# A change to a kernel

A Trainium2 kernel in Tile. Each change is traced through the code before it is run; then its result is given, and at the end why.

## The reference

~~~python
import math
import jax, jax.numpy as jnp
from jax import lax
import numpy as np
D_MODEL = 1024
BATCH = 1
SEQ = 1024
DEPTH = 1
S5_WIDTH = D_MODEL // 2
S5_GROUP = 16
S5_GROUPS = S5_WIDTH // S5_GROUP
S5_STATE = 64
ATTN_HEADS = 8
HEAD_DIM = 64
ATTN_WIDTH = ATTN_HEADS * HEAD_DIM
Q_BLOCK = 128
FFN_HIDDEN = int(math.ceil(8 * D_MODEL / 3 / 256)) * 256
N_ADA = 6
RMS_EPS = 1e-6
IN_SIZES = (S5_WIDTH, ATTN_WIDTH, ATTN_WIDTH, ATTN_WIDTH, D_MODEL, D_MODEL)
IN_SPLITS = tuple(int(s) for s in np.cumsum(IN_SIZES)[:-1])
IN_WIDTH = int(sum(IN_SIZES))
kernel_name = "hybrid_s5_stickbreaking_adaln_block"
def rmsnorm(x, g):
    xf = x.astype(jnp.float32)
    xf = xf * lax.rsqrt(jnp.mean(xf * xf, axis=-1, keepdims=True) + RMS_EPS)
    return (xf * g.astype(jnp.float32)).astype(x.dtype)
def modulate(h, shift, scale):
    return h * (1.0 + scale) + shift
def _linear_recurrence(e1, e2):
    a1, b1 = e1
    a2, b2 = e2
    return a2 * a1, a2 * b1 + b2
def s5_branch(u, lam_re, lam_im, log_dt, b_re, b_im, c_re, c_im, d_skip, w_glu, b_glu):
    bsz, seq, _ = u.shape
    uf = u.astype(jnp.float32).reshape(bsz, seq, S5_GROUPS, S5_GROUP)
    lam = lax.complex(lam_re.astype(jnp.float32), lam_im.astype(jnp.float32))
    dt = jnp.exp(log_dt.astype(jnp.float32))[:, None]
    lam_bar = jnp.exp(lam * dt)
    b = lax.complex(b_re.astype(jnp.float32), b_im.astype(jnp.float32))
    b_bar = ((lam_bar - 1.0) / lam)[..., None] * b
    bu = jnp.einsum('btgi,gpi->btgp', uf.astype(jnp.complex64), b_bar)
    a = jnp.broadcast_to(lam_bar, bu.shape)
    _, states = lax.associative_scan(_linear_recurrence, (a, bu), axis=1)
    cmat = lax.complex(c_re.astype(jnp.float32), c_im.astype(jnp.float32))
    y = jnp.einsum('btgp,gip->btgi', states, cmat).real + d_skip.astype(jnp.float32) * uf
    y = jax.nn.gelu(y.reshape(bsz, seq, S5_WIDTH))
    y = y * jax.nn.sigmoid(y @ w_glu.astype(jnp.float32) + b_glu.astype(jnp.float32))
    return y.astype(u.dtype)
def stick_breaking_attention(q, k, v):
    bsz, seq, _ = q.shape
    n_blocks = seq // Q_BLOCK
    scale = 1.0 / math.sqrt(HEAD_DIM)
    qh = q.astype(jnp.float32).reshape(bsz, n_blocks, Q_BLOCK, ATTN_HEADS, HEAD_DIM)
    qh = qh.transpose(1, 0, 3, 2, 4)
    kh = k.astype(jnp.float32).reshape(bsz, seq, ATTN_HEADS, HEAD_DIM).transpose(0, 2, 1, 3)
    vh = v.astype(jnp.float32).reshape(bsz, seq, ATTN_HEADS, HEAD_DIM).transpose(0, 2, 1, 3)
    starts = jnp.arange(n_blocks, dtype=jnp.int32) * Q_BLOCK
    key_pos = jnp.arange(seq, dtype=jnp.int32)[None, :]
    def one_block(args):
        qb, t0 = args
        z = jnp.einsum('bhqd,bhkd->bhqk', qb, kh) * scale
        q_pos = t0 + jnp.arange(Q_BLOCK, dtype=jnp.int32)[:, None]
        mask = key_pos < q_pos
        log_not = jnp.where(mask, jax.nn.log_sigmoid(-z), 0.0)
        suffix = lax.cumsum(log_not, axis=3, reverse=True) - log_not
        weights = jnp.where(mask, jnp.exp(jax.nn.log_sigmoid(z) + suffix), 0.0)
        return jnp.einsum('bhqk,bhkd->bhqd', weights, vh)
    out = lax.map(one_block, (qh, starts))
    out = out.transpose(1, 0, 3, 2, 4).reshape(bsz, seq, ATTN_WIDTH)
    return out.astype(q.dtype)
def setup_inputs(seed: int = 0) -> dict:
    key = jax.random.key(seed)
    ks = jax.random.split(key, 26)
    f32 = jnp.float32
    D, L, G, P, GS = D_MODEL, DEPTH, S5_GROUPS, S5_STATE, S5_GROUP
    def nrm(k, shape, s):
        return jax.random.normal(k, shape, f32) * s
    return {
        "x": nrm(ks[0], (BATCH, SEQ, D), 1.0),
        "c": nrm(ks[1], (BATCH, D), 1.0),
        "w_ada": nrm(ks[2], (L, D, N_ADA * D), 0.1 * D ** -0.5),
        "b_ada": nrm(ks[3], (L, N_ADA * D), 0.1),
        "norm1_g": 1.0 + nrm(ks[4], (L, D), 0.01),
        "w_in": nrm(ks[5], (L, D, IN_WIDTH), D ** -0.5),
        "lam_re": -0.5 + nrm(ks[6], (L, G, P), 0.01),
        "lam_im": jnp.pi * jnp.arange(P, dtype=f32)[None, None, :] + nrm(ks[7], (L, G, P), 0.01),
        "log_dt": jax.random.uniform(ks[8], (L, G), f32, math.log(1e-3), math.log(1e-1)),
        "b_re": nrm(ks[9], (L, G, P, GS), (2.0 * GS) ** -0.5),
        "b_im": nrm(ks[10], (L, G, P, GS), (2.0 * GS) ** -0.5),
        "c_re": nrm(ks[11], (L, G, GS, P), (2.0 * P) ** -0.5),
        "c_im": nrm(ks[12], (L, G, GS, P), (2.0 * P) ** -0.5),
        "d_skip": nrm(ks[13], (L, G, GS), 1.0),
        "w_glu": nrm(ks[14], (L, S5_WIDTH, S5_WIDTH), S5_WIDTH ** -0.5),
        "b_glu": nrm(ks[15], (L, S5_WIDTH), 0.02),
        "w_a": nrm(ks[16], (L, S5_WIDTH, D), S5_WIDTH ** -0.5),
        "w_b": nrm(ks[17], (L, ATTN_WIDTH, D), ATTN_WIDTH ** -0.5),
        "w_o": nrm(ks[18], (L, D, D), D ** -0.5),
        "norm2_g": 1.0 + nrm(ks[19], (L, D), 0.01),
        "w_ffn_gate": nrm(ks[20], (L, D, FFN_HIDDEN), D ** -0.5),
        "w_ffn_up": nrm(ks[21], (L, D, FFN_HIDDEN), D ** -0.5),
        "w_ffn_down": nrm(ks[22], (L, FFN_HIDDEN, D), FFN_HIDDEN ** -0.5),
        "norm_f_g": 1.0 + nrm(ks[23], (D,), 0.01),
    }
def reference(x, c, w_ada, b_ada, norm1_g, w_in, lam_re, lam_im, log_dt, b_re, b_im, c_re, c_im,
              d_skip, w_glu, b_glu, w_a, w_b, w_o, norm2_g, w_ffn_gate, w_ffn_up, w_ffn_down, norm_f_g):
    cond = jax.nn.silu(c)
    for l in range(DEPTH):
        mod = (cond @ w_ada[l] + b_ada[l])[:, None, :]
        sh1, sc1, g1, sh2, sc2, g2 = jnp.split(mod, N_ADA, axis=-1)
        h = modulate(rmsnorm(x, norm1_g[l]), sh1, sc1)
        proj = h @ w_in[l]
        u, q, k, v, gate_a, gate_b = jnp.split(proj, IN_SPLITS, axis=-1)
        y_a = s5_branch(u, lam_re[l], lam_im[l], log_dt[l], b_re[l], b_im[l], c_re[l], c_im[l],
                        d_skip[l], w_glu[l], b_glu[l]) @ w_a[l]
        y_b = stick_breaking_attention(q, k, v) @ w_b[l]
        merged = (jax.nn.sigmoid(gate_a) * y_a + jax.nn.sigmoid(gate_b) * y_b) @ w_o[l]
        x = x + g1 * merged
        h = modulate(rmsnorm(x, norm2_g[l]), sh2, sc2)
        ffn = (jax.nn.silu(h @ w_ffn_gate[l]) * (h @ w_ffn_up[l])) @ w_ffn_down[l]
        x = x + g2 * ffn
    return rmsnorm(x, norm_f_g)
_drawn_inputs = setup_inputs
def setup_inputs(seed=0):
    import zlib
    import numpy as np
    out = dict(_drawn_inputs(seed))
    spreads = {}
    factors = {'norm1_g': 8.0,
     'lam_re': 64.0,
     'lam_im': 64.0,
     'log_dt': 64.0,
     'b_re': 64.0,
     'b_im': 64.0,
     'c_re': 64.0,
     'c_im': 64.0,
     'd_skip': 2.8,
     'w_glu': 8.0,
     'b_glu': 64.0,
     'norm2_g': 32.291,
     'norm_f_g': 32.829}
    for name, (base, spread) in spreads.items():
        noise = np.random.default_rng([zlib.crc32(name.encode()), seed]).standard_normal(out[name].shape)
        drawn = base * np.exp(spread * noise) if base else spread * noise
        out[name] = __import__('jax').numpy.asarray(drawn.astype(out[name].dtype))
    for name, factor in factors.items():
        out[name] = (out[name] * factor).astype(out[name].dtype)
    return out
~~~

## The kernel

This version passes the check below. Parts that the changes do not touch are left out, as marked.

~~~python
import math
from contextlib import ExitStack
import concourse.bass as bass
import concourse.tile as tile
from concourse import mybir
from concourse._compat import with_exitstack
from concourse.masks import make_identity
F32 = mybir.dt.float32
F32R = mybir.dt.float32r
I32 = mybir.dt.int32
AF = mybir.ActivationFunctionType
ALU = mybir.AluOpType
PSUM = bass.MemoryType.PSUM
# ... lines 14 to 22 left out
class S5:
    def __init__(self, tc, pool, work, psum, ident, lam_reT, lam_imT, log_dtT, b_re, b_im, c_re, c_im, d_skip):
        self.tc, self.nc = tc, tc.nc
        self.pool, self.work, self.psum, self.ident = pool, work, psum, ident
# ... lines 27 to 60 left out
        nc, pool, work = self.nc, self.pool, self.work
# ... lines 62 to 67 left out
        dt, ar, th, n, r = (tmp() for _ in range(5))
# ... lines 69 to 95 left out
        s2 = an
        self.wr = wr = pool.tile([128, 16, 8], F32, name="wr")
# ... lines 98 to 101 left out
        s2, cn, sn = s2[:, :, 0], wr[:, :, 0], wi[:, :, 0]
# ... lines 103 to 159 left out
        self.C = pool.tile([128, 32, 16], F32, name="C")
# ... lines 161 to 172 left out
        ps = self.psum.tile([128, 512], F32, name="s5a")
# ... lines 174 to 176 left out
        nc, pool, work = self.nc, self.pool, self.work
        v, gp = nc.vector, nc.gpsimd
# ... lines 179 to 181 left out
        tn = work.tile([128, 4, 128], F32, name="tn", bufs=2)
# ... lines 183 to 244 left out
    def run(self, m, tabs, u_src, y_dst):
        nc, work = self.nc, self.work
        v = nc.vector
        tc_, tn, inj, o, tz = tabs
# ... lines 249 to 252 left out
        ps = []
# ... lines 254 to 262 left out
        gr = self.scr([4, 128])
# ... lines 264 to 275 left out
        h = work.tile([128, 4, 2, 128], F32, name="h")
        nc.gpsimd.memset(h[:, :, :, 0:1], 0.0)
        a, b = slice(0, 127), slice(1, 128)
        gp = nc.gpsimd.tensor_tensor
        tt(m1[:, :, a], gr[:, :, a], tc_[:, :, a], ALU.mult)
        tt(m2[:, :, a], gi[:, :, a], tn[:, :, a], ALU.mult)
        m3 = self.scr([4, 128])
        m4 = self.scr([4, 128])
        gp(m3[:, :, a], gi[:, :, a], tc_[:, :, a], ALU.mult)
        gp(m4[:, :, a], gr[:, :, a], tn[:, :, a], ALU.mult)
        for g in range(2):
            q = slice(64 * g, 64 * g + 64)
            tt(h[0:64, :, g, b], m1[q, :, a], m2[q, :, a], ALU.subtract)
            tt(h[64:128, :, g, b], m3[q, :, a], m4[q, :, a], ALU.add)
        y = work.tile([128, 8, 128], F32, name="y")
        for hf in range(2):
            p = self.psum.tile([128, 512], F32, name="s5a")
# ... lines 293 to 299 left out
        for j in range(8):
            eng = nc.sync if j % 2 else nc.scalar
            eng.dma_start(out=y_dst.rearrange("(g i) j c -> j i g c", i=16)[j], in_=y[16 * j:16 * j + 16])
P = 128
KT = 8
MASKED = -1.0e30
PRODUCTS = ((0, 0), (0, 1), (1, 0))
class Block:
    def __init__(self, tc, ins, out):
        self.tc, self.nc = tc, tc.nc
        self.i, self.out = ins, out
        self.turn = 0
    def pool(self, name, bufs=1, space=None, side="left"):
# ... lines 313 to 327 stand in the diff
        (lo_eng or nc.vector).tensor_tensor(l, st, h.bitcast(F32), ALU.subtract)
        return h, l
    def rstd(self, pool, ss, n):
        nc = self.nc
        v = pool.tile([P, n], F32, name="rv")
# ... lines 333 to 339 stand in the diff
            nc.vector.tensor_tensor(a, a, v, ALU.mult)
# ... lines 341 to 346 stand in the diff
        make_identity(nc, self.ident)
        self.identr = const.tile([P, P], F32R, name="identr")
        nc.vector.tensor_copy(self.identr, self.ident)
        mask = const.tile([P, P], F32, name="mask")
# ... lines 351 to 353 left out
        self.maskr = const.tile([P, P], F32R, name="maskr")
        nc.vector.tensor_copy(self.maskr, mask)
        self.ones = const.tile([P, 1], F32, name="ones")
        nc.vector.memset(self.ones, 1.0)
        rows = const.tile([P, P], F32, name="rows")
        ld = const.tile([16, 2], F32, name="ld")
# ... lines 360 to 364 left out
        for a, n, k in ((48, "norm1_g", 8), (56, "norm2_g", 8), (64, "b_ada", 48), (112, "b_glu", 4)):
            nc.scalar.dma_start(out=rows[a:a + k], in_=i[n].rearrange("o (k p) -> (o k) p", p=P))
        self.cols = const.tile([P, P], F32, name="cols")
        ps = self.mm.tile([P, 512], F32, name="mm")
        nc.tensor.transpose(ps[:, 0:P], rows, self.ident)
        nc.vector.tensor_copy(self.cols, ps[:, 0:P])
# ... lines 371 to 421 stand in the diff
        n = kts * 3
        j = 0
        for k in range(kts):
            for a, b in PRODUCTS:
                self.nc.tensor.matmul(ps, lhsT=w[a][:, k], rhs=act[h][:, b, k], start=(j == 0), stop=(j == n - 1))
# ... lines 427 to 445 stand in the diff
            for t in range(KT):
                ps = self.mm.tile([P, 512], F32, name="mm")
                j = 0
                for k in range(KT):
                    for a, b in PRODUCTS:
                        nc.tensor.matmul(ps[:, 0:256], lhsT=self.hT[t // 4][:, a, k, P * (t % 4):P * (t % 4) + P],
# ... lines 452 to 480 stand in the diff
            s = slice(512 * h, 512 * h + 512)
# ... lines 482 to 488 stand in the diff
            s = slice(512 * h, 512 * h + 512)
            for t, a, b in ((k[0], A, B), (k[1], B, A)):
                nc.scalar.copy(t[a, 0, s], ps[a])
                nc.vector.tensor_tensor(t[a, 1, s], ps[a], t[a, 0, s].bitcast(F32), ALU.subtract)
                nc.sync.dma_start(out=t[b, :, s].bitcast(F32), in_=t[a, :, s].bitcast(F32))
        return q, k
    def scores(self, q, k, i, work):
        nc = self.nc
        n = P * (i + 1)
# ... lines 498 to 521 stand in the diff
                ps = self.wtp.tile([P, 2, 2, P], F32, name="wtp")
                last = kb + 2 == nk
                for d in range(2):
                    for j in range(2):
                        if last and d == 1 and j == 0:
                            continue
                        nc.tensor.transpose(ps[:, d, j], w[j][:, P * (kb + d):P * (kb + d) + P], self.ident)
# ... lines 529 to 536 stand in the diff
                for d, j in parts:
                    nc.scalar.copy(h[:, d, j], ps[:, d, j])
# ... lines 539 to 545 stand in the diff
            nc.vector.tensor_tensor(o, av[0:64], o, ALU.add)
            nc.sync.dma_start(out=self.oD[64 * hd:64 * hd + 64, 256 * I:256 * I + 256], in_=o)
    def ada_rest(self, ap):
        nc, i = self.nc, self.i
        w_v = i["w_ada"].rearrange("o (p k) n -> (o p) k n", k=KT)
        for n in (4, 5, 6, 7, 8, 9, 10, 11):
# ... lines 552 to 580 stand in the diff
        y2p = pg.tile([P, 2, 4, 1024], F32R, name="pg")
        src = i["w_glu"][0].rearrange("(k p) n -> p k n", p=P)
        for c in range(2):
            w = self.w3(self.weight(src[:, :, 256 * c:256 * c + 256]), 256)
            for m in (2 * c, 2 * c + 1):
                wm = [t[:, :, P * (m % 2):P * (m % 2) + P] for t in w]
                for h in range(2):
                    s = slice(512 * h, 512 * h + 512)
# ... lines 589 to 595 stand in the diff
        for m in range(4):
            for h in range(2):
                s = slice(512 * h, 512 * h + 512)
# ... lines 599 to 605 stand in the diff
            for m in (2 * c, 2 * c + 1):
                for h in range(2):
                    s = slice(512 * h, 512 * h + 512)
                    g = []
# ... lines 610 to 616 stand in the diff
                        g.append(gt)
                    nc.vector.tensor_tensor(g[0], g[0], g[1], ALU.add)
                    self.split(mg[h][:, 0, m], mg[h][:, 1, m], g[0])
        return mg
    def attend_out(self, mg, x1, const, tp, pp, tpp):
# ... lines 622 to 626 left out
        ps = tpp.tile([P, 512], F32, name="tq")
        nc.tensor.transpose(ps[:, 0:16], rows, self.ident[0:16, 0:16])
        mod = const.tile([P, 16], F32, name="mod2")
        nc.vector.tensor_copy(mod, ps[:, 0:16])
        G = const.tile([P, KT], F32, name="G2")
        nc.vector.scalar_tensor_tensor(G, mod[:, 8:16], 1.0, self.cols[:, 56:64], ALU.add, ALU.mult)
        x_v = i["x"].rearrange("o (t p) d -> p (o t) d", p=P)
        src = i["w_o"][0].rearrange("(k p) n -> p k n", p=P)
        h2 = []
        for c in range(2):
            cs = slice(512 * c, 512 * c + 512)
            ws = [self.w3(self.weight(src[:, 2 * a:2 * a + 2, cs]), 512) for a in range(4)]
            for t in range(KT):
                xt = tp.tile([P, 512], F32, name="xt")
# ... lines 641 to 643 left out
                for k in range(KT):
                    for a, b in PRODUCTS:
                        nc.tensor.matmul(ps, lhsT=mg[t // 4][:, a, k, P * (t % 4):P * (t % 4) + P], rhs=ws[k // 2][b][:, k % 2],
                                         start=(j == 0), stop=(j == 23))
                        j += 1
                xs = x1[:, t, cs]
                nc.vector.tensor_tensor(xs, ps, g1[:, cs], ALU.mult)
                nc.gpsimd.tensor_tensor(xs, xs, xt, ALU.add)
# ... lines 652 to 658 stand in the diff
                nc.scalar.activation(xh[:, t % 2], x1[:, t], AF.Square, accum_out=ss)
                r = self.rstd(const, ss, 1)
# ... lines 661 to 663 left out
                for k in range(0, KT, 2):
# ... lines 665 to 677 left out
    def ffn(self, h2, x1, const, hp, tp, gp, dp):
# ... lines 679 to 686 left out
        def gate_up(ch):
            hid = hp.tile([P, 2, 2, 1024], F32R, name="hid")
            for j in range(2):
                m = 2 * ch + j
                ms = slice(P * m, P * m + P)
                a = self.w3(self.weight(wg[:, :, ms]))
                b = self.w3(self.weight(wu[:, :, ms]))
                for h in range(2):
                    s = slice(512 * h, 512 * h + 512)
                    pg = gp.tile([P, 512], F32, name="gu")
                    self.project(pg, a, h, h2)
# ... lines 698 to 704 stand in the diff
        def down(ch, hid):
            ws = [self.weight(wd[2 * ch + j], scale=g2) for j in range(2)]
            for t in range(KT):
                ts = slice(P * t, P * t + P)
                for c in range(2):
                    cs = slice(512 * c, 512 * c + 512)
                    ps = dp.tile([P, 512], F32, name="dn")
                    n = 0
                    for j in range(2):
                        for a, b in PRODUCTS:
                            nc.tensor.matmul(ps, lhsT=hid[:, a, j, ts], rhs=ws[j][b][:, cs], start=(n == 0), stop=(n == 5))
# ... lines 716 to 721 stand in the diff
                    r = self.rstd(const, ss, 1)
                    nc.vector.scalar_tensor_tensor(o, x1[:, t], r, gf, ALU.mult, ALU.mult)
# ... lines 724 to 731 left out
    def run(self):
        tc, nc, i = self.tc, self.nc, self.i
        with ExitStack() as es:
            dram = es.enter_context(tc.tile_pool(name="dram", bufs=1, space=bass.MemoryType.DRAM))
            self.uD = dram.tile([512, 8, P], F32, name="uD")
# ... lines 737 to 792 stand in the diff
                dp = s4.enter_context(self.pool("dn", 4, PSUM))
                self.ffn(h2, x1, const, hp, tp, gup, dp)
def hybrid_block(tc, args, out):
    Block(tc, args, out).run()
_INS = ["x", "c", "w_ada", "b_ada", "norm1_g", "w_in", "lam_re", "lam_im", "log_dt", "b_re", "b_im", "c_re", "c_im",
        "d_skip", "w_glu", "b_glu", "w_a", "w_b", "w_o", "norm2_g", "w_ffn_gate", "w_ffn_up", "w_ffn_down", "norm_f_g"]
_OUTS = [((1, 1024, 1024), "float32")]
def kernel(**inputs):
# ... lines 801 to 807 left out
    for name in _INS:
        a = _np.ascontiguousarray(inputs[name])
        arrays[f"in_{name}_dram"] = a
        args[name] = nc.dram_tensor(f"in_{name}_dram", a.shape, _mybir.dt.from_np(a.dtype), kind="ExternalInput").ap()
    outs = []
    for k, (shape, dtype) in enumerate(_OUTS):
        dt = _mybir.dt.from_np(_np.dtype(dtype))
        outs.append(nc.dram_tensor(f"out_{k}_dram", shape, dt, kind="ExternalOutput").ap())
    with _tile.TileContext(nc) as tc:
        hybrid_block(tc, args, outs[0])
    r = _run(nc, [arrays], core_ids=[0])
    got = tuple(r.results[0][f"out_{k}_dram"] for k in range(len(_OUTS)))
    return got[0]
~~~

## The check

Each version is built for the chip and then run in the instruction-level simulator with its race detector on. The run must end, and the outputs must be finite and agree with the reference within bounds. A version can fail by a data race, a semaphore race, a deadlock, NaN or inf, wrong values, a read of memory that it has not written, or a refusal by the build. The simulator fills memory that was never written with NaN and refuses most reads of bytes that still belong to an earlier tile. Tile gives a tile its slot at its first write; tiles of one tag take their slots in the order in which the code first writes them, while other ready work may be reordered; a deadlock over slots is found when the kernel is built.

## Change 1, to the kernel above

~~~diff
--- before.py
+++ after.py
@@ -313,15 +313,17 @@
         if space is None:
             return self.tc.tile_pool(name=name, bufs=bufs, side=side)
         return self.tc.tile_pool(name=name, bufs=bufs, space=space)
-    def weight(self, src, scale=None, lo_eng=None):
+    def weight(self, src, scale=None, lo_eng=None, first=None):
         nc = self.nc
-        st = self.wp.tile([P, 1024], F32, name="ws")
+        st = self.wp.tile([P, 1024], F32, name="ws", bufs=2)
         k = self.turn % len(self.wring)
         self.turn += 1
         pool, tag = self.wring[k]
         h = pool.tile([P, 1024], F32R, name=tag + "h")
         l = pool.tile([P, 1024], F32R, name=tag + "l")
-        nc.sync.dma_start(out=st.rearrange("p (a b) -> p a b", b=src.shape[-1]) if len(src.shape) == 3 else st, in_=src)
+        ld = nc.sync.dma_start(out=st.rearrange("p (a b) -> p a b", b=src.shape[-1]) if len(src.shape) == 3 else st, in_=src)
+        if first is not None:
+            self.after(ld, first)
         if scale is not None:
             nc.gpsimd.tensor_tensor(st, st, scale, ALU.mult)
         nc.scalar.copy(h, st)
@@ -333,7 +335,7 @@
         y = pool.tile([P, n], F32, name="ry")
         a = pool.tile([P, n], F32, name="ra")
         nc.vector.tensor_scalar(v, ss, 1.0 / 1024.0, 1e-6, ALU.mult, ALU.add)
-        nc.scalar.activation(y, v, AF.Ln)
+        self.after(nc.scalar.activation(y, v, AF.Ln), self.fence)
         nc.scalar.activation(y, y, AF.Exp, scale=-0.5)
         for _ in range(2):
             nc.vector.tensor_tensor(a, y, y, ALU.mult)
@@ -341,6 +343,14 @@
             nc.vector.tensor_scalar(a, a, -0.5, 1.5, ALU.mult, ALU.add)
             nc.vector.tensor_tensor(y, y, a, ALU.mult)
         return y
+    def after(self, ins, first):
+        self.tc.add_manual_dep(ins.ins, first.ins.name, mybir.DependencyInfo(mybir.DependencyClass.NoSync, mybir.DependencyReason.DATA),
+                               reason="order")
+    def exp_ln(self, first=None):
+        ins = self.tc.keep_in_program_order(self.nc.scalar.preload_act_table_set("natural_log_exp_and_others"))
+        if first is not None:
+            self.after(ins, first)
+        self.fence = ins
     def consts(self, const):
         nc, i = self.nc, self.i
         self.ident = const.tile([P, P], F32, name="ident")
@@ -371,51 +381,62 @@
         self.cond = const.tile([P, KT], F32, name="cond")
         nc.scalar.dma_start(out=self.cond, in_=i["c"].rearrange("o (p k) -> (o p) k", k=KT))
         nc.scalar.activation(self.cond, self.cond, AF.Silu)
-    def start(self, const):
+        self.exp_ln()
+    def start(self, const, up):
         nc, i = self.nc, self.i
-        x = self.C.tile([P, KT, 1024], F32, name="big")
         ss = const.tile([P, KT], F32, name="ss1")
         x_v = i["x"].rearrange("o (t p) d -> p (o t) d", p=P)
+        w_v = i["w_ada"].rearrange("o (p k) (s n) -> (o p) k s n", k=KT, n=1024)
+        self.hT = [self.PA.tile([P, 2, KT, 512], F32R, name="pa"), self.PB.tile([P, 2, KT, 512], F32R, name="pb")]
         with self.pool("s0", 1, side="right") as sp, self.pool("s0a", 2, side="right") as ap, \
-                self.pool("s0p", 1, PSUM) as pp, self.pool("s0t", 2, PSUM) as tp:
+                self.pool("s0p", 1, PSUM) as pp, self.pool("s0t", 1, PSUM) as tp, self.pool("s0m", 4, PSUM) as mp:
+            x = sp.tile([P, KT, 1024], F32, name="x")
             xT = sp.tile([P, KT, 1024], F32, name="xT")
             for t in range(KT):
                 nc.sync.dma_start(out=x[:, t], in_=x_v[:, t])
-                nc.scalar.activation(xT[:, t], x[:, t], AF.Square, accum_out=ss[:, t:t + 1])
-            r = self.rstd(const, ss, KT)
-            w_v = i["w_ada"].rearrange("o (p k) n -> (o p) k n", k=KT)
-            ps = pp.tile([P, 16], F32, name="adap")
-            for n in range(4):
-                w = ap.tile([P, KT, 512], F32, name="wa")
-                n2 = (n + 2) % 4
-                nc.sync.dma_start(out=w, in_=w_v[:, :, 512 * n2:512 * n2 + 512])
-                for q in range(4):
-                    for k in range(KT):
-                        nc.tensor.matmul(ps[:, 4 * n2 + q:4 * n2 + q + 1], lhsT=w[:, k, P * q:P * q + P], rhs=self.cond[:, k:k + 1],
-                                         start=(k == 0), stop=(k == KT - 1))
-            for t in range(KT):
-                nc.vector.tensor_scalar(x[:, t], x[:, t], r[:, t:t + 1], None, ALU.mult)
+            ps = pp.tile([P, 2, KT], F32, name="adap")
+            mod = const.tile([P, 2, KT], F32, name="mod1")
+            G = const.tile([P, KT], F32, name="G1")
+            ws = []
             for h in range(2):
+                t4 = slice(4 * h, 4 * h + 4)
+                for t in range(4 * h, 4 * h + 4):
+                    nc.scalar.activation(xT[:, t], x[:, t], AF.Square, accum_out=ss[:, t:t + 1])
+                r = self.rstd(const, ss[:, t4], 4)
+                for t in range(4):
+                    xt = x[:, 4 * h + t]
+                    if t % 2:
+                        nc.gpsimd.tensor_scalar(xt, xt, r[:, t:t + 1], None, ALU.mult)
+                    else:
+                        nc.vector.tensor_scalar(xt, xt, r[:, t:t + 1], None, ALU.mult)
                 for k in range(KT):
-                    t4 = tp.tile([P, 512], F32, name="tp")
+                    q = tp.tile([P, 512], F32, name="tp")
                     for t in range(4):
-                        nc.tensor.transpose(t4[:, P * t:P * t + P], x[:, 4 * h + t, P * k:P * k + P], self.ident)
-                    eng = nc.scalar.copy if k % 2 else nc.vector.tensor_copy
-                    eng(xT[:, k, 512 * h:512 * h + 512], t4)
-            mod = const.tile([P, 16], F32, name="mod1")
-            nc.vector.tensor_tensor(mod, ps, self.cols[:, 64:80], ALU.add)
-            G = const.tile([P, KT], F32, name="G1")
-            nc.vector.scalar_tensor_tensor(G, mod[:, 8:16], 1.0, self.cols[:, 48:56], ALU.add, ALU.mult)
-            self.hT = []
-            for h in range(2):
-                t = self.AB.tile([P, 2, KT, 512], F32R, name="ab")
-                self.hT.append(t)
-                for k in range(KT):
+                        nc.tensor.transpose(q[:, P * t:P * t + P], x[:, 4 * h + t, P * k:P * k + P], self.ident)
+                    nc.scalar.copy(xT[:, k, 512 * h:512 * h + 512], q)
+            for k in range(KT):
+                w = ap.tile([P, KT, 2, P], F32, name="wa")
+                for q in range(2):
+                    nc.sync.dma_start(out=w[:, :, q], in_=w_v[:, :, q, P * k:P * k + P])
+                if k < 3:
+                    ws.append(self.u_weight(k))
+                acc = ap.tile([P, 2, P], F32, name="acc")
+                nc.vector.tensor_scalar(acc, w[:, 0], self.cond[:, 0:1], None, ALU.mult)
+                for j in range(1, KT):
+                    nc.vector.scalar_tensor_tensor(acc, w[:, j], self.cond[:, j:j + 1], acc, ALU.mult, ALU.add)
+                for q in range(2):
+                    nc.tensor.matmul(ps[:, q, k:k + 1], lhsT=acc[:, q], rhs=self.ones, start=True, stop=True)
+                b = self.cols[:, 64:80].rearrange("p (q k) -> p q k", q=2)
+                nc.vector.tensor_tensor(mod[:, :, k], ps[:, :, k], b[:, :, k], ALU.add)
+                nc.vector.scalar_tensor_tensor(G[:, k:k + 1], mod[:, 1, k:k + 1], 1.0, self.cols[:, 48 + k:49 + k], ALU.add, ALU.mult)
+                for h in range(2):
+                    t = self.hT[h]
                     xk = xT[:, k, 512 * h:512 * h + 512]
-                    nc.scalar.activation(t[:, 0, k], xk, AF.Identity, bias=mod[:, k:k + 1], scale=G[:, k:k + 1])
-                    nc.vector.tensor_scalar(xk, xk, G[:, k:k + 1], mod[:, k:k + 1], ALU.mult, ALU.add)
-                    eng = nc.gpsimd if k % 4 == 3 else nc.vector
-                    eng.tensor_tensor(t[:, 1, k], xk, t[:, 0, k].bitcast(F32), ALU.subtract)
+                    nc.scalar.activation(t[:, 0, k], xk, AF.Identity, bias=mod[:, 0, k:k + 1], scale=G[:, k:k + 1])
+                    nc.vector.tensor_scalar(xk, xk, G[:, k:k + 1], mod[:, 0, k:k + 1], ALU.mult, ALU.add)
+                    (nc.gpsimd if h else nc.vector).tensor_tensor(t[:, 1, k], xk, t[:, 0, k].bitcast(F32), ALU.subtract)
+            for m in range(4):
+                self.u_proj(m, ws[m] if m < 3 else self.u_weight(m), [self.mm, mp, mp, self.mm][m], up)
     def in_cols(self, c0):
         return self.i["w_in"][0].rearrange("(k p) n -> p k n", p=P)[:, :, c0:c0 + P]
     def project(self, ps, w, h, act, kts=KT):
@@ -427,19 +448,18 @@
                 j += 1
     def w3(self, w, n=P):
         return [t.rearrange("p (k n) -> p k n", n=n) for t in w]
-    def u_proj(self, sp):
+    def u_weight(self, m):
+        return self.w3(self.weight(self.in_cols(P * m)))
+    def u_proj(self, m, w, pp, sp):
         nc = self.nc
-        for m in range(4):
-            w = self.w3(self.weight(self.in_cols(P * m)))
-            us = sp.tile([P, 8, P], F32, name="us")
-            for h in range(2):
-                ps = self.mm.tile([P, 512], F32, name="mm")
-                self.project(ps, w, h, self.hT)
-                nc.scalar.copy(us[:, :, 64 * h:64 * h + 64], ps.rearrange("p (c j) -> p j c", j=8))
-            nc.sync.dma_start(out=self.uD[P * m:P * m + P], in_=us)
-    def v_proj(self):
+        us = sp.tile([P, 8, P], F32, name="us")
+        for h in range(2):
+            ps = pp.tile([P, 512], F32, name="mm")
+            self.project(ps, w, h, self.hT)
+            nc.scalar.copy(us[:, :, 64 * h:64 * h + 64], ps.rearrange("p (c j) -> p j c", j=8))
+        nc.sync.dma_start(out=self.uD[P * m:P * m + P], in_=us)
+    def v_proj(self, vp):
         nc = self.nc
-        self.V = self.C.tile([P, KT, 8, P], F32R, name="big")
         src = self.i["w_in"][0].rearrange("(k p) n -> p k n", p=P)
         for c in range(2):
             ws = [self.w3(self.weight(src[:, 4 * a:4 * a + 4, 1536 + 256 * c:1792 + 256 * c]), 256) for a in range(2)]
@@ -452,29 +472,28 @@
                                          rhs=ws[k // 4][b][:, k % 4], start=(j == 0), stop=(j == 23))
                         j += 1
                 pv = ps[:, 0:256].rearrange("p (h d) -> p h d", d=64)
-                hv = self.V[:, t, 4 * c:4 * c + 4, 0:64]
-                nc.scalar.copy(hv, pv)
-                nc.vector.tensor_tensor(self.V[:, t, 4 * c:4 * c + 4, 64:128], pv, hv.bitcast(F32), ALU.subtract)
-    def gates(self, gp):
+                v = vp.tile([P, 4, P], F32R, name="vst")
+                nc.scalar.copy(v[:, :, 0:64], pv)
+                nc.vector.tensor_tensor(v[:, :, 64:128], pv, v[:, :, 0:64].bitcast(F32), ALU.subtract)
+                nc.sync.dma_start(out=self.vD[P * t:P * t + P, 4 * c:4 * c + 4], in_=v.bitcast(F32))
+    def gate(self, g, m, gp, first=None):
         nc = self.nc
-        for g in range(2):
-            for m in range(KT):
-                w = self.w3(self.weight(self.in_cols(2048 + 1024 * g + P * m)))
-                for h in range(2):
-                    ps = self.mm.tile([P, 512], F32, name="mm")
-                    self.project(ps, w, h, self.hT)
-                    st = gp.tile([P, 512], F32, name="gst")
-                    if (2 * m + h) % 2:
-                        nc.vector.tensor_copy(st, ps)
-                    else:
-                        nc.scalar.copy(st, ps)
-                    nc.sync.dma_start(out=self.gD[g, P * m:P * m + P, 512 * h:512 * h + 512], in_=st)
-    def qk_proj(self, hp, qp, kp):
+        w = self.w3(self.weight(self.in_cols(2048 + 1024 * g + P * m), first=first))
+        for h in range(2):
+            ps = self.mm.tile([P, 512], F32, name="mm")
+            self.project(ps, w, h, self.hT)
+            st = gp.tile([P, 512], F32, name="gst")
+            if (2 * m + h) % 2:
+                nc.vector.tensor_copy(st, ps)
+            else:
+                nc.scalar.copy(st, ps)
+            nc.sync.dma_start(out=self.gD[g, P * m:P * m + P, 512 * h:512 * h + 512], in_=st)
+    def qk_proj(self, hp, qp, kp, first):
         nc = self.nc
         q = [qp.tile([P, 1024], F32R, name="q") for _ in range(2)]
         k = [kp.tile([P, 2, 1024], F32R, name="k") for _ in range(2)]
         A, B = slice(0, 64), slice(64, 128)
-        wq = self.w3(self.weight(self.in_cols(512 + P * hp)))
+        wq = self.w3(self.weight(self.in_cols(512 + P * hp), first=first))
         for h in range(2):
             ps = self.mm.tile([P, 512], F32, name="mm")
             self.project(ps, wq, h, self.hT)
@@ -482,7 +501,7 @@
             for t, a, b in ((q[0], A, B), (q[1], B, A)):
                 nc.scalar.activation(t[a, s], ps[a], AF.Copy, scale=0.125)
                 nc.vector.scalar_tensor_tensor(t[b, s], ps[a], 0.125, t[a, s].bitcast(F32), ALU.mult, ALU.subtract)
-        wk = self.w3(self.weight(self.in_cols(1024 + P * hp)))
+        wk = self.w3(self.weight(self.in_cols(1024 + P * hp), first=first))
         for h in range(2):
             ps = self.mm.tile([P, 512], F32, name="mm")
             self.project(ps, wk, h, self.hT)
@@ -498,24 +517,27 @@
         z = self.zp.tile([P, 1024], F32, name="z")
         for c in range(0, n, 512):
             e = min(c + 512, n)
-            nc.tensor.matmul(z[:, c:e], lhsT=q[:, P * i:P * i + P], rhs=k[:, 0, c:e], start=True, stop=False)
+            self.z_mm = nc.tensor.matmul(z[:, c:e], lhsT=q[:, P * i:P * i + P], rhs=k[:, 0, c:e], start=True, stop=False)
             nc.tensor.matmul(z[:, c:e], lhsT=q[:, P * i:P * i + P], rhs=k[:, 1, c:e], start=False, stop=(e < n))
         nc.tensor.matmul(z[:, n - P:n], lhsT=self.identr, rhs=self.maskr, start=False, stop=True)
         z = z[:, 0:n]
         a = work.tile([P, 1024], F32, name="wa")[:, 0:n]
-        r = work.tile([P, 1024], F32, name="wr")[:, 0:n]
+        r = work.tile([P, 1024], F32, name="wr", bufs=3)[:, 0:n]
         nc.scalar.activation(a, z, AF.Abs)
         nc.scalar.activation(a, a, AF.Exp, scale=-1.0)
         nc.scalar.activation(a, a, AF.Ln, bias=1.0)
         nc.vector.tensor_scalar(r, z, 0.0, None, ALU.max)
         nc.vector.tensor_tensor_scan(r[:, ::-1], a[:, ::-1], r[:, ::-1], 0.0, ALU.add, ALU.add)
         nc.vector.tensor_tensor(r, z, r, ALU.subtract)
-        nc.scalar.activation(r, r, AF.Exp)
+        self.last_exp = nc.scalar.activation(r, r, AF.Exp)
         return r
-    def head(self, hd, q, k, work, wt, op):
+    def head(self, hd, q, k, V, work, wt, op):
         nc = self.nc
         for I in range(4):
-            w = [self.scores(q, k, 2 * I + j, work) for j in range(2)]
+            w = []
+            for j in range(2):
+                w.append(self.scores(q, k, 2 * I + j, work))
+                self.marks.append(self.z_mm)
             av = self.avp.tile([P, 512], F32, name="av")[:, 0:256]
             nk = 2 * I + 2
             for kb in range(0, nk, 2):
@@ -529,8 +551,8 @@
                 h = wt.tile([P, 2, 2, P], F32R, name="wth")
                 l = wt.tile([P, 2, 2, P], F32R, name="wtl")
                 if last:
-                    nc.gpsimd.memset(h[:, 1, 0].bitcast(F32), 0.0)
-                    nc.gpsimd.memset(l[:, 1, 0].bitcast(F32), 0.0)
+                    nc.vector.memset(h[:, 1, 0].bitcast(F32), 0.0)
+                    nc.vector.memset(l[:, 1, 0].bitcast(F32), 0.0)
                     parts = [(0, slice(0, 2)), (1, slice(1, 2))]
                 else:
                     parts = [(slice(0, 2), slice(0, 2))]
@@ -539,7 +561,7 @@
                     nc.vector.tensor_tensor(l[:, d, j], ps[:, d, j], h[:, d, j].bitcast(F32), ALU.subtract)
                 for d in range(2):
                     for t, x in enumerate((h, l)):
-                        nc.tensor.matmul(av, lhsT=self.V[:, kb + d, hd], rhs=x[:, d].rearrange("p j q -> p (j q)"),
+                        nc.tensor.matmul(av, lhsT=V[:, kb + d, hd % 2], rhs=x[:, d].rearrange("p j q -> p (j q)"),
                                          start=(kb + d == 0 and t == 0), stop=(kb + d == nk - 1 and t == 1))
             o = op.tile([64, 256], F32, name="o")
             nc.scalar.copy(o, av[64:128])
@@ -552,29 +574,37 @@
             acc = ap.tile([P, 512], F32, name="acc", bufs=1)
             for k in range(KT):
                 w = ap.tile([P, 512], F32, name="aw", bufs=2)
-                nc.sync.dma_start(out=w, in_=w_v[:, k, 512 * n:512 * n + 512])
+                nc.gpsimd.dma_start(out=w, in_=w_v[:, k, 512 * n:512 * n + 512])
                 if k == 0:
                     nc.gpsimd.tensor_scalar(acc, w, self.cond[:, k:k + 1], None, ALU.mult)
                 else:
                     nc.gpsimd.tensor_scalar(w, w, self.cond[:, k:k + 1], None, ALU.mult)
                     nc.gpsimd.tensor_tensor(acc, acc, w, ALU.add)
-            ps = self.mm.tile([P, 512], F32, name="mm")
-            nc.tensor.matmul(ps[0:1], lhsT=self.ones, rhs=acc, start=True, stop=True)
-            row = ap.tile([1, 512], F32, name="arow", bufs=1)
-            nc.scalar.dma_start(out=row, in_=i["b_ada"][:, 512 * n:512 * n + 512])
-            nc.vector.tensor_tensor(row, ps[0:1], row, ALU.add)
-            nc.sync.dma_start(out=self.mD[:, 512 * (n - 4):512 * (n - 4) + 512], in_=row)
+            nc.gpsimd.dma_start(out=self.aD[:, n - 4], in_=acc)
+    def ada_rows(self, yp, tp, pa):
+        nc = self.nc
+        for n in range(0, 8, 2):
+            t = yp.tile([P, 8, P], F32, name="raw").rearrange("p a b -> p (a b)")
+            nc.sync.dma_start(out=t.rearrange("p (a b) -> p a b", a=2), in_=self.aD[:, n:n + 2])
+            for j in range(2):
+                c = 512 * (n + j)
+                row = tp.tile([P, 512], F32, name="sg")[0:1]
+                nc.sync.dma_start(out=row, in_=self.i["b_ada"][:, 2048 + c:2560 + c])
+                ps = pa.tile([P, 512], F32, name="pa")
+                nc.tensor.matmul(ps[0:1], lhsT=self.ones, rhs=t[:, 512 * j:512 * j + 512], start=True, stop=True)
+                nc.vector.tensor_tensor(row, ps[0:1], row, ALU.add)
+                nc.sync.dma_start(out=self.mD[:, c:c + 512], in_=row)
     def split(self, hi, lo, src, eng=None):
         self.nc.scalar.copy(hi, src)
         (eng or self.nc.vector).tensor_tensor(lo, src, hi.bitcast(F32), ALU.subtract)
-    def merge(self, pg, tp, pa):
+    def merge(self, yp_, pg, tp, pa):
         nc, i = self.nc, self.i
-        big = self.AB.tile([P, 2, 4, 1024], F32, name="ab")
-        raw, y = big[:, 0], big[:, 1]
+        y = yp_.tile([P, 4, 1024], F32, name="y")
+        yp = pg.tile([P, 2, 4, 1024], F32R, name="pg")
         for m in range(4):
-            nc.sync.dma_start(out=raw[:, m], in_=self.yD[P * m:P * m + P].rearrange("p j c -> p (j c)"))
-            nc.scalar.activation(y[:, m], raw[:, m].rearrange("p (j c) -> p c j", j=8), AF.Gelu_apprx_tanh)
-        yp = pg.tile([P, 2, 4, 1024], F32R, name="pg")
+            raw = yp_.tile([P, 8, P], F32, name="raw")
+            nc.sync.dma_start(out=raw, in_=self.yD[P * m:P * m + P])
+            self.after(nc.scalar.activation(y[:, m], raw.rearrange("p j c -> p c j"), AF.Gelu_apprx_tanh), self.last_exp)
         for m in range(4):
             self.split(yp[:, 0, m], yp[:, 1, m], y[:, m])
         halves = lambda t: [t[:, :, :, 0:512], t[:, :, :, 512:1024]]
@@ -589,7 +619,7 @@
                     ps = pa.tile([P, 512], F32, name="pa")
                     self.project(ps, wm, h, halves(yp), 4)
                     sg = tp.tile([P, 512], F32, name="sg")
-                    nc.scalar.activation(sg, ps, AF.Sigmoid, bias=self.cols[:, 112 + m:113 + m])
+                    sig = nc.scalar.activation(sg, ps, AF.Sigmoid, bias=self.cols[:, 112 + m:113 + m])
                     nc.vector.tensor_tensor(sg, y[:, m, s], sg, ALU.mult)
                     self.split(y2p[:, 0, m, s], y2p[:, 1, m, s], sg)
         op = pg.tile([P, 2, 4, 1024], F32R, name="pg")
@@ -599,7 +629,7 @@
                 o = tp.tile([P, 512], F32, name="sg")
                 nc.sync.dma_start(out=o, in_=self.oD[P * m:P * m + P, s])
                 self.split(op[:, 0, m, s], op[:, 1, m, s], o)
-        mg = [self.AB.tile([P, 2, KT, 512], F32R, name="ab"), self.C.tile([P, 2, KT, 512], F32R, name="big")]
+        mg = [self.PA.tile([P, 2, KT, 512], F32R, name="pa"), self.PB.tile([P, 2, KT, 512], F32R, name="pb")]
         srcs = [i[n][0].rearrange("(k p) n -> p k n", p=P) for n in ("w_a", "w_b")]
         for c in range(4):
             ws = [self.w3(self.weight(s[:, :, 256 * c:256 * c + 256]), 256) for s in srcs]
@@ -610,7 +640,7 @@
                     for b in range(2):
                         gt = tp.tile([P, 512], F32, name=f"g{b}")
                         nc.sync.dma_start(out=gt, in_=self.gD[b, P * m:P * m + P, s])
-                        nc.scalar.activation(gt, gt, AF.Sigmoid)
+                        self.after(nc.scalar.activation(gt, gt, AF.Sigmoid), sig)
                         ps = pa.tile([P, 512], F32, name="pa")
                         self.project(ps, [t[:, :, P * (m % 2):P * (m % 2) + P] for t in ws[b]], h, halves((y2p, op)[b]), 4)
                         nc.vector.tensor_tensor(gt, ps, gt, ALU.mult)
@@ -652,7 +682,7 @@
                 if c == 0:
                     continue
                 if t % 4 == 0:
-                    h2.append(self.AB.tile([P, 2, KT, 512], F32R, name="ab"))
+                    h2.append((self.PC, self.PA)[t // 4].tile([P, 2, KT, 512], F32R, name="pa"))
                 if t % 2 == 0:
                     xh = tp.tile([P, 2, 1024], F32, name="xh", bufs=1)
                 ss = const.tile([P, 1], F32, name="ss2", bufs=2)
@@ -698,7 +728,7 @@
                     pu = gp.tile([P, 512], F32, name="gu")
                     self.project(pu, b, h, h2)
                     t = tp.tile([P, 512], F32, name="ft")
-                    nc.scalar.activation(t, pg, AF.Silu)
+                    self.silu = nc.scalar.activation(t, pg, AF.Silu)
                     nc.vector.tensor_tensor(t, pu, t, ALU.mult)
                     self.split(hid[:, 0, j, s], hid[:, 1, j, s], t)
             return hid
@@ -716,6 +746,8 @@
                             n += 1
                     nc.vector.tensor_tensor(x1[:, t, cs], ps, x1[:, t, cs], ALU.add)
                 if ch == NC - 1:
+                    if t == 0:
+                        self.exp_ln(self.silu)
                     o = tp.tile([P, 1024], F32, name="oo")
                     ss = const.tile([P, 1], F32, name="ss3", bufs=2)
                     nc.scalar.activation(o, x1[:, t], AF.Square, accum_out=ss)
@@ -737,56 +769,69 @@
             self.yD = dram.tile([512, 8, P], F32, name="yD")
             self.oD = dram.tile([512, 1024], F32, name="oD")
             self.gD = dram.tile([2, 1024, 1024], F32, name="gD")
+            self.vD = dram.tile([1024, 8, P], F32, name="vD")
+            self.aD = dram.tile([P, 8, 512], F32, name="aD")
             self.mD = dram.tile([1, 4096], F32, name="mD")
             const = es.enter_context(self.pool("const"))
-            self.AB = es.enter_context(self.pool("ab", 2))
-            self.wp = es.enter_context(self.pool("w", 2))
+            self.wp = es.enter_context(self.pool("w", 4))
             self.wring = [(self.wp, "w")]
-            cs = ExitStack()
-            self.C = cs.enter_context(self.pool("c"))
+            self.PA = es.enter_context(self.pool("pa"))
+            pb = ExitStack()
+            self.PB = pb.enter_context(self.pool("pb"))
             with ExitStack() as s1:
                 self.mm = s1.enter_context(self.pool("mm", 2, PSUM))
                 self.consts(const)
-                self.start(const)
                 gp = s1.enter_context(self.pool("g", 2, side="right"))
-                with self.pool("s5", 1, side="right") as pool, self.pool("s5w", 1, side="right") as work, \
-                        self.pool("us", 1, side="right") as up, self.pool("s5p", 2, PSUM) as psum:
-                    s5 = S5(tc, pool, work, psum, self.ident, self.cols[:, 16:32], self.cols[:, 32:48], self.cols[:, 0:16],
-                            *(i[n] for n in ("b_re", "b_im", "c_re", "c_im", "d_skip")))
-                    self.u_proj(up)
-                    for m in range(4):
-                        s5.run(m, s5.tables(m), self.uD[P * m:P * m + P], self.yD[P * m:P * m + P])
-                    self.v_proj()
+                with self.pool("us", 2, side="right") as up:
+                    self.start(const, up)
+                    with self.pool("s5", 1, side="right") as pool, self.pool("s5w", 1, side="right") as work, \
+                            self.pool("vs", 2, side="right") as vp, self.pool("s5p", 2, PSUM) as psum:
+                        s5 = S5(tc, pool, work, psum, self.ident, self.cols[:, 16:32], self.cols[:, 32:48], self.cols[:, 0:16],
+                                *(i[n] for n in ("b_re", "b_im", "c_re", "c_im", "d_skip")))
+                        for m in range(4):
+                            s5.run(m, s5.tables(m), self.uD[P * m:P * m + P], self.yD[P * m:P * m + P])
+                        self.v_proj(vp)
+                        for m in range(KT):
+                            self.gate(0, m, gp)
                 with ExitStack() as s2:
                     qp = s2.enter_context(self.pool("q", 3, side="right"))
                     kp = s2.enter_context(self.pool("k", 3, side="right"))
+                    vp = s2.enter_context(self.pool("v", 2, side="right"))
                     work = s2.enter_context(self.pool("work", 2, side="right"))
-                    wt = s2.enter_context(self.pool("wt", 3, side="right"))
+                    wt = s2.enter_context(self.pool("wt", 2, side="right"))
                     op = s2.enter_context(self.pool("o", 2, side="right"))
+                    ap = s2.enter_context(self.pool("ar", 1, side="right"))
                     self.zp = s2.enter_context(self.pool("zp", 2, PSUM))
                     self.wtp = s2.enter_context(self.pool("wtp", 1, PSUM))
                     self.avp = s2.enter_context(self.pool("avp", 1, PSUM))
+                    self.ada_rest(ap)
+                    self.marks = []
                     for hp in range(4):
-                        q, k = self.qk_proj(hp, qp, kp)
+                        V = vp.tile([P, KT, 2, P], F32R, name="V")
+                        nc.sync.dma_start(out=V.bitcast(F32), in_=self.vD.rearrange("(t p) h d -> p t h d", p=P)[:, :, 2 * hp:2 * hp + 2])
+                        q, k = self.qk_proj(hp, qp, kp, self.marks[-8] if hp else None)
                         for a in range(2):
-                            self.head(2 * hp + a, q[a], k[a], work, wt, op)
-                    self.gates(gp)
+                            self.head(2 * hp + a, q[a], k[a], V, work, wt, op)
+                    for m in range(KT):
+                        self.gate(1, m, gp, self.marks[8 * m])
             with ExitStack() as s3:
+                yp = s3.enter_context(self.pool("y", 1, side="right"))
                 pg = s3.enter_context(self.pool("pg", 2, side="right"))
                 tp = s3.enter_context(self.pool("mt", 2, side="right"))
-                self.mm = s3.enter_context(self.pool("mm3", 2, PSUM))
-                pa = s3.enter_context(self.pool("pa", 6, PSUM))
-                self.ada_rest(tp)
-                mg = self.merge(pg, tp, pa)
+                pa = s3.enter_context(self.pool("pa", 8, PSUM))
+                mg = self.merge(yp, pg, tp, pa)
+                self.ada_rows(yp, tp, pa)
             with ExitStack() as s4:
                 xp = s4.enter_context(self.pool("x1", 1, side="right"))
                 x1 = xp.tile([P, KT, 1024], F32, name="x1")
-                wx = s4.enter_context(self.pool("wx", 3, side="right"))
-                self.wring = [(self.wp, "w"), (wx, "wx"), (wx, "wx"), (self.wp, "w"), (wx, "wx")]
+                self.PC = s4.enter_context(self.pool("pc", 1, side="right"))
+                wx = s4.enter_context(self.pool("wx", 1, side="right"))
+                self.wring = [(self.wp, "w")] * 4 + [(wx, "wx")]
                 self.turn = 0
+                self.exp_ln()
                 with self.pool("ot", 2, side="right") as tp, self.pool("wop", 4, PSUM) as pp, self.pool("tq", 2, PSUM) as tpp:
                     h2 = self.attend_out(mg, x1, const, tp, pp, tpp)
-                cs.close()
+                pb.close()
                 hp = s4.enter_context(self.pool("hid", 2))
                 tp = s4.enter_context(self.pool("ft", 2, side="right"))
                 gup = s4.enter_context(self.pool("gu", 4, PSUM))
~~~

### Trace

**Step 1, the hunks in order.**
- `weight`: `ws` gets bufs=2; an optional manual dependency on its load.
- `rstd`, `after`, `exp_ln`: fences on the Ln activation and table preloads.
- `start`: x moves to the right pool; `xT` is used per half h; ada is reduced on Vector with `acc`; hT goes to PA/PB; u_proj is moved in.
- `u_proj`/`u_weight` are separated. `v_proj` goes through `vst` to `vD`. `gate` handles one m.
- `qk_proj`: its weight loads take `first`.
- `scores`/`head`: `wr` bufs=3, marks, per-pair V, memsets on Vector.
- `ada_rest` writes `aD`; the new `ada_rows` writes `mD`.
- `merge`: y and raw in their own pool, mg in PA/PB, sigmoid ordering.
- `attend_out`: h2 in PC and PA. `ffn`: silu fence.
- `run`: pools, PSUM counts and phases.

**Step 2, weight slots.** Do three weights held in `start` block the fourth? `self.wp` now has 4 bufs, so `wh` and `wl` have 4 slots each, and `ws` has 2 that free after the split. Weights 0, 1, 2 are taken at k = 0, 1, 2, and `self.u_weight(m)` at m=3 takes the fourth. No slot has to be reused before a u_proj, so no cycle arises.

**Step 3, rstd and fences.** `self.fence` is set by `self.exp_ln()` at the end of `consts`, before `start` calls `rstd`. The const tiles `rv`, `ry`, `ra` have one slot each; the second call (h=1) comes after the scalings of h=0 that read r. Width 4 matches `ss[:, t4]`, and r[:, t] for t in 0..3 pairs with `x[:, 4 * h + t]`. The Pool scaling reads SBUF only. These lines are consistent.

**Step 4, xT in `start`.** `xT` is [P, 8, 1024] and has two uses. The first is as a discard output: `nc.scalar.activation(xT[:, t], x[:, t], AF.Square, accum_out=ss[:, t:t + 1])`, which writes all 1024 columns of block t. The second is the transposed input: `nc.scalar.copy(xT[:, k, 512 * h:512 * h + 512], q)`. The old code ran all eight squares before any transpose. Does the new loop over h keep that?

- h=0: squares go to blocks 0, 1, 2, 3. The copies then put transposed tokens 0..511 into columns 0..511 of blocks 0..7. Blocks 0..3 are properly overwritten in that half.
- h=1: `for t in range(4 * h, 4 * h + 4)` gives t = 4, 5, 6, 7. The square at t=4 writes `xT[:, 4]`, columns 0..1023, and so replaces the transposed h=0 data in columns 0..511 of block 4. Blocks 5, 6, 7 go the same way.
- The h=1 copies then write only columns 512..1023 of every block.

After both trips, `xT[:, 4..7, 0:512]` holds x squared of tokens 512..1023, laid out token by partition, in place of normalized features 512..1023 of tokens 0..511. Could a later line restore them? The k loop only reads: `xk = xT[:, k, 512 * h:512 * h + 512]`, then `nc.scalar.activation(t[:, 0, k], xk, AF.Identity, ...)`. Nothing rewrites the blocks in between.

Could order save it? The squares and copies touch the same bytes of one tile and are kept in written order, so the square of t=4 always follows the h=0 copy of k=4. Both run on ScalarE, whose queue is strict FIFO according to the Trainium skill's PSUM material. The overwrite is ordered because both touch the same bytes of one tile, which are kept in written order: no race, and the bytes are written and finite.

**Step 5, how far the fault reaches.** For k = 4..7, hT[0] holds the squares, scaled and shifted. Half of the contraction of every projection of tokens 0..511 is wrong: u, q, k, v and both gates. With `norm1_g` scaled by 8, h is large and `merged` is not negligible beside x. The S5 scan and attention also carry the error into tokens 512..1023. The final rmsnorm does not remove a direction error. The output should lie far outside bounds.

**Step 6, the ada arithmetic.** `acc` sums w[:, j]·cond[:, j] over j; the matmul with `ones` sums over partitions and gives [P, 1] in `ps[:, q, k:k+1]`. s=0 is shift and s=1 is scale. `cols[:, 64:80]` viewed as q=2, k=8 matches. Each group is a single start/stop matmul, so clearing the bank's bits harms no accumulation.

**Step 7, PSUM.** In `start`: mm 2 + adap 1 + tp 1 + s0m 4 = 8. In s2: mm 2 + zp 2×2 + wtp 1 + avp 1 = 8. In s3: 8. In s4: 4+2, then 4+4. All of these fit.

**Step 8, SBUF.** Without const, KiB per partition in s3: w 8+16+16 = 40, PA and PB 64, y and raw 20, pg 64, mt 12, in total 200. The passing version had 24+96+64+20 = 204 there. `start` needs 104+4+8+64+18 = 198. s2 needs 196. The S5 phase has 8 less than before beside its unseen pools. The s4 phases have 188 in the printed tiles, as before. PB is the last left pool when `pb.close()` runs, so `hid` may follow it.

**Step 9, the V path.** `vst` [P, 4, P] is written in full and stored to `vD[P*t.., 4*c:4*c+4]`; V loads heads 2hp and 2hp+1, and `hd % 2` picks the right one. `self.marks[-8]` at hp=1 is an entry of the list's 16, and `self.marks[8 * m]` reaches 56 of 64. Every `first` is earlier in the program than its dependent, so no cycle results.

**Step 10, the tail.** mg[0] in PA is read for t<4; at c=1, t=4 its last reader has been written before h2[1] takes PA, and h2[0] sits in PC. In `ada_rows`, `aD[:, n:n+2]` fills 1024 columns, and the b_ada offset 2048+c equals the old 512·n. `sig` and `self.silu` are set before use. What `attend_out` reads from `mD` is in lines left out.

**Step 11, weighing.** One certain fault stands: the h=1 squares clobber `xT[:, 4:8, 0:512]`. It gives finite values in a fixed order, so neither the race detector nor the NaN check should catch it. No refusal or deadlock was found that would come earlier. The forecast is that the kernel builds, runs to the end, and differs from the reference.

Verdict before the run: it gives wrong values (chance of passing: 3 in 100).

### Result

The version gave wrong values.

~~~text
output 0 (1, 1024, 1024): relative error 8.396e-01 (under 2e-2 is asked for); farthest at (0, 479, 903): -279.6684875488281 for 129.14230346679688
~~~

## Trying a fix

Step 4 names the fault: the second half's discarded squares overwrite `xT[:, 4:8, 0:512]`. The relative error 8.396e-01 against 2e-2 fits that; its farthest point, token 479, lies in the damaged first half. All squares must precede the first transposed copy.

~~~diff
--- before.py
+++ after.py
@@ -395,4 +395,5 @@
             for t in range(KT):
                 nc.sync.dma_start(out=x[:, t], in_=x_v[:, t])
+                nc.scalar.activation(xT[:, t], x[:, t], AF.Square, accum_out=ss[:, t:t + 1])
             ps = pp.tile([P, 2, KT], F32, name="adap")
             mod = const.tile([P, 2, KT], F32, name="mod1")
@@ -401,6 +402,4 @@
             for h in range(2):
                 t4 = slice(4 * h, 4 * h + 4)
-                for t in range(4 * h, 4 * h + 4):
-                    nc.scalar.activation(xT[:, t], x[:, t], AF.Square, accum_out=ss[:, t:t + 1])
                 r = self.rstd(const, ss[:, t4], 4)
                 for t in range(4):
~~~

Every square now comes before any copy into `xT`, and the two trips of copies fill both halves of all eight blocks, so no square survives. `ss` is complete before either `rstd`, which still works on four columns. No tile, slot or PSUM bank is added. The remaining risk is a second value error or race that the large error hid, above all in the left-out lines; the printed paths look consistent, so a pass is likely. Chance of passing: 88 in 100.

The patched version passed the check.

The run confirms that the patched version agrees with the reference within bounds; it was not run on a chip. The patch cures the fault. It gives up an overlap: the h=0 copies into blocks 4..7 now wait for the squares of t=4..7, and so for those loads of `x`. The sentence "All squares must precede the first transposed copy" asks for more than the shared tile needs: the square of `x[:, t]` has to come only before the copies into block t of `xT`. The other place to mend is the `out` of the squares: a scratch area that no finished copy occupies would keep them per half.

## Why change 1 failed

A discard output is still a write: it may cover part of a result only while it comes before every write of that part, or after the last read of it. The extents of the squares and of the transposed copies in `xT` decide this. Before change 1, all eight squares preceded the first copy, which protected these lines. A chip would be harmed too (not run): both writers are on ScalarE, which the Trainium skill's PSUM page calls strict FIFO, and the overwrite is what the program order asks for.

The trace in hindsight. The forecast before the run was right. Step 4 decided it by following columns 0..511 of blocks 4..7 through both trips; step 5 carried the damage to every projection.

One sentence of step 4 is false: the k loop does not only read `xT`, since `nc.vector.tensor_scalar(xk, xk, G[:, k:k + 1], mod[:, 0, k:k + 1], ALU.mult, ALU.add)` writes `xk` in place. That write restores nothing, so the conclusion stands. In step 2, "No slot has to be reused before a u_proj" is too wide: it holds for `wh` and `wl`, but `ws` has two slots and the third weight reuses one, which is free after the split of the first, so no cycle arises.

Recounted: PSUM 8 banks in `start`, s2 and s3; SBUF without const 200 against 204 KiB in s3, 198 in `start`, 196 in s2; 64 marks, highest gate index 56. The s4 total of 188 in step 8 counts the printed tiles alone, without those in left-out lines of `attend_out` and `ffn`, and step 10 leaves the read of `mD` in `attend_out` open.

The failing run settles that the build accepted the space, the fences and the slots, and that no check stopped it earlier. The pass of the patched version adds that the rest of the change, the V, `aD` and `mD` paths included, gives an output within bounds; none of these paths was tested alone.

To carry over. When a one-pass step is folded into a loop over parts and its discard output shares a tile with a real result, compare the extent of the scratch write in each later trip with what earlier trips have filled and later code still reads.
